# A change to a kernel

A Trainium2 kernel in Tile. Each change is traced through the code before it is run; then its result is given, and at the end why.

## The inputs

From the reference program:

~~~python
D_MODEL = 1024
BATCH = 1
SEQ = 128
DEPTH = 1
DEC_BATCH = 1
DEC_SEQ = 512
PAST_LEN = 128
GRID_W = 64
D_A = 512
NH_A = 4
DH_A = D_A // NH_A
CHUNK = 128
D_B = 512
CONV_W = 31
D_FF = 2816
FFN_CONV = 3
N_MOD = 6
SPLIT_SIZES = (D_A, D_A, D_A, D_A, NH_A, NH_A, NH_A, NH_A, 2 * D_B, D_MODEL, D_MODEL)
IN_COLS = 4 * D_A + 4 * NH_A + 2 * D_B + 2 * D_MODEL
FORGET_BIAS = 3.0
EPS = 1e-6
kernel_name = "hybrid_mlstm_conformer_dit_step"
_first_inputs = setup_inputs
_narrow_inputs = setup_inputs
~~~

The reference program's inputs, by name, type and shape:

~~~text
x_prompt: float32 [1, 128, 1024]
x_sample: float32 [1, 512, 1024]
c: float32 [1, 1024]
state_C: float32 [1, 1, 2, 4, 128, 128]
state_n: float32 [1, 1, 2, 4, 128]
state_m: float32 [1, 1, 2, 4]
c_ctx: float32 [1024]
w_ada: float32 [1, 1024, 6144]
b_ada: float32 [1, 6144]
norm1_g: float32 [1, 1024]
w_in: float32 [1, 1024, 5136]
b_in: float32 [1, 5136]
mlstm_norm_g: float32 [1, 512]
w_proj_a: float32 [1, 512, 1024]
conv_dw_w: float32 [1, 31, 512]
conv_dw_b: float32 [1, 512]
conv_ln_g: float32 [1, 512]
conv_ln_b: float32 [1, 512]
w_proj_b: float32 [1, 512, 1024]
w_out: float32 [1, 1024, 1024]
norm2_g: float32 [1, 1024]
w_up: float32 [1, 1024, 5632]
ffn_dw_w: float32 [1, 3, 3, 2816]
ffn_dw_b: float32 [1, 2816]
w_down: float32 [1, 2816, 1024]
final_norm_g: float32 [1024]
~~~

## The kernel

This version passes the check below. Parts that the changes do not touch are left out, as marked.

~~~python
from contextlib import ExitStack
import numpy as np
import concourse.bass as bass
import concourse.tile as tile
from concourse import mybir
from concourse._compat import with_exitstack
F32 = mybir.dt.float32
F32R = mybir.dt.float32r
BF16 = mybir.dt.bfloat16
AF = mybir.ActivationFunctionType
ALU = mybir.AluOpType
P = 128
D = 1024
KD = D // P
NCTX = 128
NLAT = 512
T = NCTX + NLAT
TH = T // 2
NH = 4
NCH = T // P
CONV_W = 31
PADW = 15
TF = 656
D_FF = 2816
NF = D_FF // P
NFH = NF // 2
GRID_W = 64
ROWP = GRID_W + 1
NROW = NLAT // GRID_W
GF = NCTX + 1 + NROW * ROWP
EPS = 1e-6
QS = float(P) ** -0.5
BIG = 1e30
_COLS = {}
_n = 0
for _name, _w in [("c", 16), ("b_ada", 48), ("norm1_g", 8), ("b_q", 4), ("b_k", 4), ("b_o", 4), ("b_gi", 1),
                  ("b_gf", 1), ("b_ua", 4), ("b_ub", 4), ("b_ga", 8), ("b_gb", 8), ("mlstm_g", 4),
                  ("conv_b", 4), ("ln_g", 4), ("ln_b", 4), ("conv_w", 4 * CONV_W), ("norm2_g", 8),
                  ("ffn_b", NF), ("ffn_w", NF * 9), ("final_g", 8), ("m0", 1)]:
    _COLS[_name] = (_n, _n + _w)
    _n += _w
NCOLS = _n
NSEL = 128 + 128 + 4 + 8 + 8
NMASK = 2 * 128
ROUNDS = [list(range(6 * r, 6 * r + 6)) for r in range(3)]
LASTF = list(range(18, NF))
UPS = [list(range(0, 7)), list(range(7, 13)), list(range(13, 19)), list(range(19, NF))]
NPR = 3
FORMS = ["A11", "S1", "S2", "A12", "S3", "S4", "A22"]
READS = [("S1", "S3", "A22"), ("A11", "S2", "A12", "S3", "S4")]
FW_ = NPR * P
NA = 38
NA2 = 21
NAD = 4
HOLE = 600.0
NB = 15
NC2 = 11
SLACK = 450.0
ROOM = 400.0
COLD = 0.0
TL = 384
SLACK_FFN = -1000.0
MARGIN = 0.0
NFST = 256
NAD1 = 6
NST = 3
NWT = 3
FIRST = [("u", 0), ("u", 4), ("g", 0), ("k", 0)]
ORDER = [("u", 0), ("g", 0), ("k", 0), ("q", 0), ("k", 1), ("q", 1), ("u", 1), ("v", 0), ("u", 2), ("u", 3),
         ("k", 2), ("q", 2), ("k", 3), ("q", 3), ("v", 1), ("o", 0), ("o", 1), ("o", 2), ("o", 3)]
BRANCH = [(w[0], int(w[1])) for w in
          "g0 g1 a0 a1 g2 a2 g3 a3 b0 b1 g4 a4 b2 g5 a5 b3 g6 a6 b4 g7 a7 b5 b6 b7".split()]
def _blocks():
    b = []
    held = {0: 2, 1: 3}
    for k in range(KD):
        b += [(nm, k, m) for nm, m in FIRST]
    for nm, m in ORDER:
        if nm == "v":
            held[len(b) // GB] = len(b) // GB + NWT
            held[len(b) // GB + 1] = 0
            b += [("v", k, 2 * m + i) for k in range(KD) for i in range(2)]
# ... lines 83 to 86 left out
    for nm, m in BRANCH:
# ... lines 88 to 94 left out
    for nm in ("upA", "upB"):
# ... lines 96 to 98 left out
    for i, fs in enumerate(UPS):
# ... lines 100 to 102 left out
        if i < len(ROUNDS):
            ev, od_ = ROUNDS[i][0::2], ROUNDS[i][1::2]
            for q in range(4):
                pairs[len(b) // GB] = (i, q)
                for m in (2 * q + 1, 2 * q):
                    n = [("dn", k, m) for k in ev] + [("dn", k, m) for k in od_]
                    b += n + n[:GB - len(n)]
        else:
            for nm, npre in (("dnA", 3), ("dnB", 0)):
                b += [(nm, f, m) for m in range(npre) for f in LASTF[:-1]]
                b += [(nm, LASTF[-1], m) for m in range(npre)]
                b += [(nm, f, m) for m in range(npre, 8) for f in LASTF]
    return b, held, pairs
GB = 8
BLOCKS, HELD, PAIRS = _blocks()
NSTART = 2
NGRP = -(-len(BLOCKS) // GB)
UNITS = []
for _g in range(NGRP):
    if _g in PAIRS:
        UNITS += [("f", _g, _j) for _j in range(len(FORMS))]
    elif _g - 1 not in PAIRS:
        UNITS.append(("c", _g, 0))
UNIT_AT = {_u: _i for _i, _u in enumerate(UNITS)}
class _Timed:
    def __init__(self, eng, order, key):
        self._eng, self._order, self._key = eng, order, key
    def __getattr__(self, name):
        fn = getattr(self._eng, name)
        def call(*args, **kw):
            ops = [a for a in (*args, *kw.values()) if hasattr(a, "tensor")]
            if self._key == "V":
                self._order.before(ops)
            self._order.issue(self._key, name, ops, args, kw)
            return fn(*args, **kw)
        return call
class _Order:
    LAT = 150.0
    SETS = {AF.Sqrt: 0, AF.Exp: 1, AF.Tanh: 1, AF.Ln: 2, AF.Gelu_apprx_tanh: 3}
    def __init__(self):
        self.free = {"Q": 1700.0}
        self.ready = {}
        self.side = []
        self.bg = {}
        self.line = None
        self.filling = False
        self.table = None
        self.hold = False
        self.slack = SLACK
        self.used = {}
        self.rings = {}
        self.avail = {}
    @property
    def now(self):
        return self.free.get("PE", 0.0)
    @staticmethod
    def _size(ap):
        n = 1
        for d in ap.shape[1:]:
            n *= d
        return n
    def cost(self, key, name, ops, args, kw):
        n = self._size(ops[0])
        if key == "PE":
            n = self._size(ops[2])
            if name == "transpose":
                return n / 1.2
            if ops[2].tensor.dtype == F32:
                return n / (2.4 if kw.get("tile_position") is not None else 0.6) + 10
            return n / 2.4 + 3 if n >= 256 or ops[2].tensor.dtype == BF16 else 213.0
        points = sum(57 for a in ops[1:] if self._size(a) == 1 < n)
        if key == "S":
            f = ([a for a in (*args, *kw.values()) if isinstance(a, AF)] or [AF.Copy])[0]
            c = 51 + n / 1.2 + 93 * ("accum_out" in kw) + 45 * (f != AF.Copy) + (48 if points else 0)
            if f in self.SETS and self.SETS[f] != self.table:
                self.table = self.SETS[f]
                c += 1283
            return c
        if key == "V":
            fast = name in ("tensor_scalar", "tensor_copy", "memset")
            if name == "reciprocal":
                return 70 + 6.2 * n
            return 70 + points + n / (1.92 if fast else 0.96)
        if key == "G":
            return 70 + n * 1.1
        return ops[0].shape[0] * n * 4 / 360.0
    def issue(self, key, name, ops, args, kw):
        out, ins = ops[0], ops[1:]
        acc = kw.get("accum_out")
        t = max([self.free.get(key, 0.0)] + [self.ready.get(a.tensor.name, 0.0) for a in ins if a is not acc])
        if key == "Q":
            t = max(t, self.now)
        t = max(t, self.avail.pop(out.tensor.name, 0.0))
        if key in ("V", "S", "G"):
            t = max(t, self.ready.get(out.tensor.name, 0.0) - self.LAT)
        t += self.cost(key, name, ops, args, kw) * (2 if key == "PE" and t < COLD else 1)
        self.free[key] = t
        done = t + (2000.0 if key == "Q" else self.LAT)
        for a in (out,) if acc is None else (out, acc):
            self.ready[a.tensor.name] = done
        for a in ops:
            self.used[a.tensor.name] = max(done, self.used.get(a.tensor.name, 0.0))
        if self.line is not None and key in ("V", "S", "G"):
            self.line[0] = max(self.line[0], done)
    def ring(self, key, tile_, bufs):
        names = self.rings.setdefault(key, [])
        names.append(tile_.tensor.name)
        if len(names) > bufs:
            self.avail[names[-1]] = self.used.get(names[-1 - bufs], 0.0)
        return tile_
    def force(self, t):
        while not t[2]:
            self._go(t)
    def before(self, ops):
        while self.idle_work() and not self.filling:
            t = max(self.ready.get(a.tensor.name, 0.0) for a in ops[1:] or ops)
            if t < self.free.get("V", 0.0) + HOLE:
                break
            self.fill()
    def spawn(self, gen):
        t = [0.0, gen, False]
        self.side.append(t)
        self._go(t)
        return t
    def _go(self, t):
        outer, self.line = self.line, t
        t[0] = self.now
        try:
            wait = next(t[1])
            t[0] = max(t[0] if wait is None else wait, self.now + 50.0)
        except StopIteration:
            t[2] = True
            self.side.remove(t)
        self.line = outer
    def until(self, *tiles):
        while True:
            t = max(self.ready.get(a.tensor.name, 0.0) for a in tiles) + MARGIN
            if t <= self.now:
                return
            yield t
    def room(self, key):
        while self.free.get(key, 0.0) > self.now + ROOM:
            yield self.free[key] - ROOM
    def step(self):
        for t in list(self.side):
            if not t[2] and t[0] <= self.now:
                self._go(t)
        while self.idle_work() and self.free.get("V", 0.0) < self.now + (SLACK if min(self.bg) < 20 else self.slack):
            self.fill()
    def finish_one(self):
        first = min((s for s in self.side if s is not self.line), key=lambda s: s[0])
        self.free["PE"] = max(self.now, first[0])
        self._go(first)
        self.step()
    def finish(self, *tasks):
        for t in tasks:
            while not t[2]:
                self.finish_one()
    def idle_work(self):
        return any(lane < 20 or not self.hold for lane in self.bg)
    def later(self, tag, fn, lane=0):
        self.bg.setdefault(lane, []).append((tag, fn))
    def fill(self):
        outer, self.line = self.line, None
        self.filling = True
        lane = min(self.bg, key=lambda k: k // 10)
        work = self.bg.pop(lane)
        work.pop(0)[1]()
        if work:
            self.bg[lane] = work
        self.line = outer
        self.filling = False
    def waits(self, tag):
        return any(t == tag for work in self.bg.values() for t, _ in work)
    def need(self, tag):
        while self.waits(tag):
            self.fill()
@with_exitstack
def tile_trunk(
# ... lines 282 to 290 left out
    ada2_d: bass.AP,
    w_d: bass.AP,
    cst_d: bass.AP,
    yT: bass.AP,
    ocst: bass.AP,
    om: bass.AP,
):
    nc = tc.nc
    od = _Order()
    V, S, G, PE, Q = (_Timed(e, od, k) for e, k in ((nc.vector, "V"), (nc.scalar, "S"), (nc.gpsimd, "G"),
                                                    (nc.tensor, "PE"), (nc.sync, "Q")))
    cp = ctx.enter_context(tc.tile_pool(name="cp", bufs=1))
    ap = ctx.enter_context(tc.tile_pool(name="ap", bufs=NA))
    sp = ctx.enter_context(tc.tile_pool(name="sp", bufs=NST))
    wp = ctx.enter_context(tc.tile_pool(name="wp", bufs=NWT))
    sm = ctx.enter_context(tc.tile_pool(name="sm", bufs=2))
    pools = {}
    def psum_pools(nmm, nps, banks):
        if pools:
            pools["stack"].close()
        pools["stack"] = st = ExitStack()
        pools["nmm"], pools["nps"], pools["banks"] = nmm, nps, banks
        od.rings.clear()
        pools["mm"] = st.enter_context(tc.tile_pool(name=f"mm{nmm}", bufs=nmm, space=bass.MemoryType.PSUM))
        pools["ps"] = st.enter_context(tc.tile_pool(name=f"ps{nps}", bufs=nps, space=bass.MemoryType.PSUM))
    psum_pools(2, 4, 2)
    ctx.enter_context(tc.manual_schedule())
    first = ExitStack()
    adp = first.enter_context(tc.tile_pool(name="adp", bufs=2 * NAD1))
    def A(shape, dt=F32, name="a"):
        return ap.tile(shape, dt, tag="A", name=name)
    def small(shape, name):
        if shape[1] >= 64:
            return A(shape, name=name)
        return sm.tile(shape, F32, tag=name, name=name)
    def mm_ps():
        if pools["banks"] == 1:
            return mm_bank(), mm_bank()
        return od.ring("mm", pools["mm"].tile([P, 2, 512], F32, tag="mm", name="mm"), pools["nmm"])
    def mm_bank():
        return od.ring("mm", pools["mm"].tile([P, 512], F32, tag="mm", name="mm"), pools["nmm"])
    def bank(pt, h):
        return pt[h][:, 0:TH] if isinstance(pt, tuple) else pt[:, h, 0:TH]
    def ps():
        return od.ring("ps", pools["ps"].tile([P, 512], F32, tag="ps", name="ps"), pools["nps"])
    def halves(t):
        return t[:, 0:T].rearrange("p (h n) -> p h n", h=2)
    HALF = [slice(0, TH), slice(TH, T)]
    cols = cp.tile([P, NCOLS], F32, name="cols")
    sel = cp.tile([P, NSEL], F32, name="sel")
# ... lines 341 to 343 left out
    def col(name, i=0):
        a = _COLS[name][0] + i
        return cols[:, a:a + 1]
    def colr(name):
        a, b = _COLS[name]
        return cols[:, a:b]
    bidx = {b: i for i, b in enumerate(BLOCKS)}
    stage = {}
    ready = {}
    lines = {}
    live = {}
    raws = {}
    def load(g, must=True):
        if g in stage or g in ready or g in raws or g >= NGRP:
            return
        while len(live) >= NST:
            if not must:
                return
            od.force(next(t for t in lines.values() if not t[2]))
        t = od.ring("st", sp.tile([P, GB * P], F32, tag="st", name="wst"), NST)
        n = 2 * FW_ if g in PAIRS or g - 1 in PAIRS else GB * P
        Q.dma_start(t[:, 0:n], w_d[g, :, 0:n])
        stage[g] = t
        live[g] = 1 if n == GB * P else len(READS[g not in PAIRS])
    def prep(g):
        if g in ready or g >= NGRP:
            return
        load(g)
        src = stage.pop(g)
        hi = od.ring("wh", wp.tile([P, GB * P], F32R, tag="wh", name="wh"), NWT)
        lo = od.ring("wl", wp.tile([P, GB * P], F32R, tag="wl", name="wl"), NWT)
        def parts():
            yield from od.until(src)
            S.activation(hi, src, AF.Copy)
            yield
            V.tensor_sub(lo, src, hi.bitcast(F32))
            live.pop(g)
        ready[g] = (hi, lo)
        lines[g] = od.spawn(parts())
    sums_, form_at = {}, {}
    def prep_form(g, j):
        u = ("f", g, j)
        if u in form_at:
            return
        for gg in (g, g + 1):
            if gg not in raws:
                load(gg)
                raws[gg] = stage.pop(gg)
        t2, t1 = raws[g], raws[g + 1]
        a21, a22, a11, a12 = t2[:, 0:FW_], t2[:, FW_:2 * FW_], t1[:, 0:FW_], t1[:, FW_:2 * FW_]
        tag = ("wh", "wl")[UNIT_AT[u] % 2]
        w = od.ring(tag, wp.tile([P, GB * P], F32R, tag=tag, name=tag), NWT)
        hi, lo = w[:, 0:FW_], w[:, 512:512 + FW_]
        nm = FORMS[j]
        def parts():
            yield from od.until(t1, t2)
            if nm[0] == "A":
                src = {"A11": a11, "A12": a12, "A22": a22}[nm]
            else:
                while nm in ("S2", "S4") and (g, {"S2": "S1", "S4": "S2"}[nm]) not in sums_:
                    yield
                src = sums_[g, nm] = A([P, FW_], name="sf")
                if nm == "S1":
                    V.tensor_add(src, a21, a22)
                else:
                    x, y = {"S2": (sums_.get((g, "S1")), a11), "S3": (a11, a21), "S4": (a12, sums_.get((g, "S2")))}[nm]
                    V.tensor_sub(src, x, y)
                if nm in ("S2", "S4"):
                    sums_.pop((g, {"S2": "S1", "S4": "S2"}[nm]))
                if nm in ("S3", "S4"):
                    sums_.pop((g, nm))
                yield
            S.activation(hi, src, AF.Copy)
            yield
            V.tensor_sub(lo, src, hi.bitcast(F32))
            for gg in (g, g + 1):
                if nm in READS[gg - g]:
                    live[gg] -= 1
                    if not live[gg]:
                        live.pop(gg)
        if nm == "A22":
            raws.pop(g), raws.pop(g + 1)
        form_at[u] = (hi, lo)
        lines[u] = od.spawn(parts())
    def ahead(i):
        room = 2 * NWT
        while i < len(UNITS):
            kind, g, j = UNITS[i]
            room -= 2 if kind == "c" else 1
            if room < 0:
                break
            if kind == "c":
                prep(g)
            else:
                prep_form(g, j)
            i += 1
        n = 0
        while i < len(UNITS) and n < NST - 1:
            kind, g, j = UNITS[i]
            for gg in (g,) if kind == "c" else (g, g + 1):
                if n < NST - 1 and gg not in raws:
                    load(gg, False)
                    n += 1
            i += 1 if kind == "c" else len(FORMS) - j
    def form(g, j):
        u = ("f", g, j)
        ahead(UNIT_AT[u])
        od.force(lines.pop(u))
        return form_at[u]
    state = {"g": -1}
    def W(b, width=P):
# ... lines 455 to 468 left out
        hi, lo = ready[g]
        return hi[:, o * P:o * P + width], lo[:, o * P:o * P + width]
    def three(out, whl, xhl, first, last, shared=0, again=False):
        (wh, wl), (xh, xl) = whl, xhl
        for i, (o, s) in enumerate(out):
# ... lines 474 to 482 left out
        od.step()
    def mtile(mat, m, ks, xs, pt=None, first=True, last=True):
        pt = mm_ps() if pt is None else pt
        outs = [(bank(pt, h), HALF[h]) for h in range(2)]
        for i, k in enumerate(ks):
            three(outs, W((mat, k, m)), xs[i], first and i == 0, last and i == len(ks) - 1)
        return pt
    def views(pt, t, rows=slice(0, P)):
        if isinstance(pt, list):
            return [(a[rows], t[:, s]) for a, s in pt]
        if isinstance(pt, tuple):
            return [(bank(pt, h)[rows], t[:, HALF[h]]) for h in range(2)]
        return [(pt[rows, :, 0:TH], halves(t))]
    def split(src, name, hi=None, lo=None):
        hi = A([P, T], F32R, name + "h") if hi is None else hi
        lo = A([P, T], F32R, name + "l") if lo is None else lo
        S.activation(hi, src, AF.Copy)
        V.tensor_sub(lo, src, hi.bitcast(F32))
        return hi, lo
    ones32 = cp.tile([P, 32], F32, name="ones32")
    V.memset(ones32, 1.0)
    epsc = cp.tile([P, 1], F32, name="epsc")
    V.memset(epsc, EPS)
    bgrp = T // 4
    def colsum_into(pc, tile_, n, first, last):
        for g in range(4):
            PE.matmul(pc[32 * g:32 * g + 32, 0:n], lhsT=ones32, rhs=tile_[:, g * n:(g + 1) * n],
                      start=first, stop=last, tile_position=(0, 32 * g))
    def bcast(r, n):
        out = []
        for h in range(2):
            pt = ps()
            for j in range(2):
                g = 2 * h + j
                PE.matmul(pt[:, j * n:(j + 1) * n], lhsT=sel[:, 256 + g:257 + g].to_broadcast([P, P]), rhs=r,
                          start=True, stop=True)
            out.append(pt[:, 0:2 * n])
        return out
    def rstd(src, w, scale, name):
        y = small([P, w], name + "y")
        S.activation(y, src, AF.Sqrt, scale=scale, bias=epsc)
        v = small([P, w], name + "v")
        V.tensor_scalar(v, src, scale, EPS, op0=ALU.mult, op1=ALU.add)
        V.reciprocal(y, y)
        t = small([P, w], name + "t")
        V.tensor_mul(t, y, y)
        V.scalar_tensor_tensor(t, t, -0.5, v, op0=ALU.mult, op1=ALU.mult)
        V.scalar_tensor_tensor(y, t, 1.5, y, op0=ALU.add, op1=ALU.mult)
        return y
    def sqrt_table():
        t = small([P, 1], "warm")
        S.activation(t, epsc, AF.Sqrt)
# ... lines 535 to 543 left out
    def ada1_load(j):
        t = [adp.tile([P, 4, 256], F32, tag="ad1", name="adst") for _ in range(2)]
        for i in range(2):
            Q.dma_start(t[i], ada1_d[j, :, 4 * i:4 * i + 4, :])
        adst[j] = t
# ... lines 549 to 565 left out
    sc_pad = cp.tile([P, KD, 32], F32, name="sc_pad")
    V.memset(sc_pad, 0.0)
    V.tensor_scalar(sc_pad[:, :, 0:2], th.rearrange("p (k c) -> p k c", c=2), 0.5, None, op0=ALU.mult)
    mods = cp.tile([P, 48, 2], F32, name="mods")
    sc1p = cp.tile([P, 8], F32, name="sc1p")
    V.tensor_scalar(sc1p, colr("b_ada")[:, 8:16], 1.0, None, op0=ALU.add)
    halfc = cp.tile([P, 40], F32, name="halfc")
    HC = {}
    o = 0
    for nm in ("b_ua", "b_ub", "b_o", "mlstm_g", "ln_g", "ln_b", "b_ga", "b_gb"):
# ... lines 576 to 580 left out
    def hcol(name, i):
        return halfc[:, HC[name] + i:HC[name] + i + 1]
    a1 = cp.tile([P, 8, 2], F32, name="a1")
# ... lines 584 to 644 left out
        for i, (nm, m) in enumerate(FIRST):
# ... lines 646 to 648 left out
    def tile_of(nm, m):
        return pu[FIRST.index((nm, m))] if (nm, m) in FIRST else mtile(nm, m, range(KD), hs)
# ... lines 651 to 653 left out
        for src, dst in views(pa, y):
# ... lines 655 to 657 left out
        for src, dst in views(pb, t):
# ... lines 659 to 663 left out
    def glu_out(m, t, y, g):
        yield from od.until(t)
        V.scalar_tensor_tensor(g[:, 0:NCTX], t[:, 0:NCTX], 1.0, y[:, 0:NCTX], op0=ALU.add, op1=ALU.mult)
        V.scalar_tensor_tensor(g[:, NCTX + PADW:T + PADW], t[:, NCTX:T], 1.0, y[:, NCTX:T],
                               op0=ALU.add, op1=ALU.mult)
        add_conv(m, g)
    z = [None] * 4
    MID = CONV_W // 2
    def conv_tap(m, g, j):
        d = j - MID
        w = col("conv_w", m * CONV_W + j)
        if d == 0:
            z[m] = A([P, TF], name="z")
            S.activation(z[m], g, AF.Identity, scale=w, bias=col("conv_b", m))
        else:
            a, b = max(0, -d), TF - max(0, d)
            V.scalar_tensor_tensor(z[m][:, a:b], g[:, a + d:b + d], w, z[m][:, a:b],
                                   op0=ALU.mult, op1=ALU.add)
    def add_conv(m, g):
        for j in [MID] + [j for j in range(CONV_W) if j != MID]:
            od.later("conv", lambda m=m, g=g, j=j: conv_tap(m, g, j), 10 + m % 2)
        conv_in.append(m)
    conv_in = []
    modp = cp.tile([P, 32, 2, 2], F32, name="modp")
    cb = []
    def ada_cond():
        for c in range(2):
            for i in range(2):
                t = A2([P, 512], name="cb")
                Q.dma_start(t, crow_d[c:c + 1, 512 * i:512 * i + 512].to_broadcast([P, 512]))
                e = A2([P, 512], name="cbt")
                S.activation(e, t, AF.Tanh, scale=0.5)
                cb.append(t)
                od.later("cond", lambda t=t, e=e: V.scalar_tensor_tensor(t, e, 1.0, t, op0=ALU.add, op1=ALU.mult), 20)
    adq = {}
    def ada_load(n):
        if n < 64:
            t, i = divmod(n, 2)
            st = adp2.tile([P, 512], F32, tag="ad", name="ad")
            Q.dma_start(st, ada2_d[t, :, 512 * i:512 * i + 512])
            adq[n] = st
    def ada_tile(n, c):
        t, i = divmod(n, 2)
        if n not in adq:
            ada_load(n)
        st = adq[n]
        junk = sm.tile([P, 512], BF16, tag="junk", name="junk", bufs=2)
        V.scalar_tensor_tensor(junk, st, 0.5, cb[2 * c + i], op0=ALU.mult, op1=ALU.mult,
                               accum_out=modp[:, t, i, c:c + 1])
        if c == 1:
            adq.pop(n)
            ada_load(n + NAD)
    def ada_done(a, b):
        V.tensor_add(mods[:, 16 + a:16 + b, :], modp[:, a:b, 0, :], modp[:, a:b, 1, :])
        V.tensor_add(mods[:, 16 + a:16 + b, :], mods[:, 16 + a:16 + b, :],
                     colr("b_ada")[:, 16 + a:16 + b].unsqueeze(2).to_broadcast([P, b - a, 2]))
    mid = ExitStack()
    mc = mid.enter_context(tc.tile_pool(name="mc", bufs=1))
    bp = mid.enter_context(tc.tile_pool(name="bp", bufs=NB))
    cp2 = mid.enter_context(tc.tile_pool(name="cp2", bufs=NC2))
    vp = mid.enter_context(tc.tile_pool(name="vp", bufs=2 * NCH))
    P1 = P + 1
    def B(shape, name):
        return bp.tile(shape, F32, tag="B", name=name)
    def C2(shape, name):
        return cp2.tile(shape, F32, tag="C", name=name)
    kT = {}
    qT = {}
    bqs = cp.tile([P, 4], F32, name="bqs")
    V.tensor_scalar(bqs, colr("b_q"), QS, None, op0=ALU.mult)
    def kq_tile(nm, m):
        pt = tile_of(nm, m)
        t = A([P, T], name=nm)
        for src, dst in views(pt, t):
            if nm == "k":
                S.activation(dst, src, AF.Identity, bias=col("b_k", m))
            else:
                S.activation(dst, src, AF.Identity, scale=QS, bias=bqs[:, m:m + 1])
        (kT if nm == "k" else qT)[m] = t
# ... lines 743 to 745 left out
    for p in range(2):
        for c in range(NCH):
            t = vp.tile([P, 2, P1], F32, tag="v", name="va")
# ... lines 749 to 751 left out
    def v_tile(p):
        for c in range(NCH):
            o = mm_ps()[:, 0, 0:256]
            tok = slice(c * P, (c + 1) * P)
            for k in range(KD):
                three([(o, slice(0, 256))], (hs[k][0][:, tok], hs[k][1][:, tok]), W(("v", k, 2 * p), 256),
                      k == 0, k == KD - 1)
            V.tensor_tensor(va[p, c][:, :, 0:P], o.rearrange("p (a b) -> p a b", a=2),
                            vb[:, 256 * p:256 * p + 256].rearrange("p (a b) -> p a b", a=2), op=ALU.add)
        vdone.append(p)
    GR = 64
    FW, BW = slice(0, 4), slice(32, 36)
    ca = mc.tile([P, NCH, P], F32, name="ca")
    ej = mc.tile([P, NCH, GR], F32, name="ej")
    decb = mc.tile([P, 8, NCH], F32, name="decb")
    ones64 = mc.tile([GR, P], F32, name="ones64")
    V.memset(ones64, 1.0)
    MR = A([P, T], F32R, name="MR")
    IR = A([P, T], F32R, name="IR")
    def gates(pg):
        gi = A([GR, T], name="gi")
        for src, dst in views(pg, gi, slice(0, GR)):
            S.activation(dst, src, AF.Identity, bias=col("b_gi")[0:GR])
        az = A([GR, T], name="az")
        for src, dst in views(pg, az, slice(GR, P)):
            S.activation(dst, src, AF.Abs, bias=col("b_gf")[GR:P])
        lf = A([GR, T], name="lf")
        for src, dst in views(pg, lf, slice(GR, P)):
            V.tensor_scalar(dst, src, col("b_gf")[GR:P], 0.0, op0=ALU.add, op1=ALU.min)
        S.activation(az, az, AF.Exp, scale=-1.0)
        S.activation(az, az, AF.Ln, bias=1.0)
# ... lines 783 to 791 left out
        M = A([GR, T], name="M")
# ... lines 793 to 842 left out
        for src, dst in ((M, MR), (inter, IR)):
# ... lines 844 to 860 left out
    Ca = mc.tile([P, 8, P + 1], F32, name="Ca")
# ... lines 862 to 864 left out
    maskb = mc.tile([P, 2, 4, P], BF16, name="maskb")
    for d in range(2):
        V.tensor_copy(maskb[:, d], mk0[:, d * P:(d + 1) * P].unsqueeze(1).to_broadcast([P, 4, P]))
    identb = mc.tile([P, P], BF16, name="identb")
    V.tensor_copy(identb, ident)
    selM = mc.tile([P, 8], F32R, name="selM")
# ... lines 871 to 874 left out
    PR = {}
# ... lines 876 to 919 left out
    def scan(p, d):
# ... lines 921 to 923 left out
        row = 32 * d
        def pre(c, last):
            V.tensor_mul(E[c][:, d], kq[c][:, 1], E[c][:, d])
            if last:
                return None
            kw = C2([P, 2, P], "kw")
            for i, h in enumerate(hd):
                S.activation(kw[:, i, :], kq[c][:, 0, i, :], AF.Copy, scale=ca[:, c, GR + row + h:GR + row + h + 1])
            return kw
        kw = pre(order[0], False)
        for n, c in enumerate(order):
# ... lines 935 to 956 left out
            rd = sm.tile([P, 2], F32, tag="rd", name="rd", bufs=4)
# ... lines 958 to 975 left out
    def square(p, c):
        yield from od.until(hf_[p, c])
        sq = C2([P, 2, P], "hsq")
        for i in range(2):
            S.activation(sq[:, i, :], hf_[p, c][:, i, :], AF.Square, accum_out=sa_[p][:, c, i:i + 1])
# ... lines 981 to 983 left out
        while not all(t[2] for t in t_sq[p]):
# ... lines 985 to 987 left out
        while any(h not in sgo for h in hd):
# ... lines 989 to 1028 left out
    def conv_norm():
        while len(conv_in) < 4 or od.waits("conv"):
            yield
        yield from od.until(*z)
# ... lines 1033 to 1059 left out
        while not all(t[2] for t in ts_):
# ... lines 1061 to 1066 left out
        S.activation(z[m], z[m], AF.Identity, scale=hcol("ln_g", m), bias=hcol("ln_b", m))
# ... lines 1068 to 1075 left out
        hi, lo = zs[m] = A([P, T], F32R, "zh"), A([P, T], F32R, "zl")
# ... lines 1077 to 1081 left out
    def gate_tile(nm, m):
        pt = mtile(nm, m, range(KD), hs)
        t = A2([P, T], name=nm) if m in (2, 3) else A([P, T], name=nm)
        for src, dst in views(pt, t):
            S.activation(dst, src, AF.Tanh, scale=0.5, bias=hcol("b_" + nm, m))
        sgt[nm, m] = t
    def o_tile(m):
        pt = mtile("o", m, range(KD), hs)
        t = A([P, T], name="sgo")
        S.activation(halves(t), pt[:, :, 0:TH], AF.Tanh, scale=0.5, bias=hcol("b_o", m))
        S.activation(t, t, AF.Identity, scale=hcol("mlstm_g", m), bias=hcol("mlstm_g", m))
        sgo[m] = t
    t_gates = t_ml = None
    for nm, m in ORDER:
# ... lines 1096 to 1107 left out
    mg = []
    ap2 = adp2 = None
    def A2(shape, dt=F32, name="b"):
        return ap2.tile(shape, dt, tag="B", name=name)
    def close_mid():
        nonlocal ap2, adp2
        od.finish(t_ml)
        od.finish(*t_ho)
        mid.close()
        ap2 = ctx.enter_context(tc.tile_pool(name="ap2", bufs=NA2))
        adp2 = ctx.enter_context(tc.tile_pool(name="adp2", bufs=NAD))
        ada_cond()
        for n in range(NAD):
            ada_load(n)
        for n in range(64):
            tag = ("g1", "m2", "m2", "g2")[n // 16]
            for c in range(2):
                od.later(tag, lambda n=n, c=c: ada_tile(n, c), 20)
# ... lines 1126 to 1128 left out
    def project(m, nm, src):
        pt = mtile(nm, m, range(4), src)
        t = sgt["ga" if nm == "pa" else "gb", m]
        for src, dst in views(pt, t):
            V.scalar_tensor_tensor(dst, dst, 1.0, src, op0=ALU.add, op1=ALU.mult)
    for nm, m in BRANCH:
        if nm == "g":
# ... lines 1136 to 1149 left out
    def pieces(s):
        return [(c, max(a, s.start), min(b, s.stop)) for c, a, b in ((0, 0, NCTX), (1, NCTX, T))
                if max(a, s.start) < min(b, s.stop)]
    def mhalf(mat, m, ks, xs, s, pt=None, first=True, last=True):
        pt = mm_bank()[:, 0:s.stop - s.start] if pt is None else pt
        for i, k in enumerate(ks):
            three([(pt, s)], W((mat, k, m)), xs[i], first and i == 0, last and i == len(ks) - 1)
        return pt
    def residual(xj, pt, gate, s):
        for c, a, b in pieces(s):
            V.scalar_tensor_tensor(xj[:, a:b], pt[:, a - s.start:b - s.start], gate[:, c:c + 1], xj[:, a:b],
                                   op0=ALU.mult, op1=ALU.add)
# ... lines 1162 to 1166 left out
    def square_sum(m, s, sums, name):
        sq = A([P, s.stop - s.start], name=name)
        S.activation(sq, x2[m][:, s], AF.Square)
        if m in (0, KD - 1):
            sums.append(sq)
            return
        yield from od.until(sq)
        V.tensor_add(sums[0], sums[0], sq)
    def sums_in(sums, adds, n):
        while not all(t[2] for t in adds):
            yield
        pc = ps()
        for i in range(2):
            yield from od.until(sums[i])
            colsum_into(pc, sums[i], n, i == 0, i == 1)
        return pc[:, 0:n]
    def bcast_part(r):
        pt = ps()
        n = r.shape[1]
        for g in range(4):
            PE.matmul(pt[:, g * n:(g + 1) * n], lhsT=sel[:, 256 + g:257 + g].to_broadcast([P, P]), rhs=r,
                      start=True, stop=True)
        return pt[:, 0:4 * n]
    a2 = cp.tile([P, 8, 2], F32, name="a2")
# ... lines 1191 to 1208 left out
        while not all(t[2] for t in ts_):
            yield
        od.hold = h == 0
# ... lines 1212 to 1226 left out
    g1h = cp.tile([P, 8, 2], F32, name="g1h")
# ... lines 1228 to 1247 left out
    def lat_rows(t):
        return t[:, NCTX + 1:GF].rearrange("p (r w) -> p r w", w=ROWP)
    acts = {}
    def ffn_tap(f, g, acc, i):
        L0 = NCTX + 1
        dh, dw = TAPS[i]
        off = dh * ROWP + dw
        if dh == 0:
            a, b = max(0, -dw), GF - max(0, dw)
        else:
            a, b = max(L0, L0 - dh * ROWP), min(GF, GF - dh * ROWP)
            b = min(b, GF - off)
        V.scalar_tensor_tensor(acc[:, a:b], g[:, a + off:b + off], col("ffn_w", 9 * f + 4 + 3 * dh + dw),
                               acc[:, a:b], op0=ALU.mult, op1=ALU.add)
    TAPS = [(0, 0)] + [(dh, dw) for dh in (0, -1, 1) for dw in (-1, 0, 1) if dh or dw]
    accs = {}
    t_act = {}
    def ffn_gate(f, pgt):
        od.need(("ffn", f - 2))
        g = gb_[f % 2]
        S.activation(g[:, 0:NCTX], bank(pgt, 0)[:, 0:NCTX], AF.Copy)
        S.activation(lat_rows(g)[:, 0:3, 0:GRID_W], bank(pgt, 0)[:, NCTX:TH].rearrange("p (r w) -> p r w", w=GRID_W), AF.Copy)
        S.activation(lat_rows(g)[:, 3:8, 0:GRID_W], bank(pgt, 1).rearrange("p (r w) -> p r w", w=GRID_W), AF.Copy)
        accs[f] = acc = A([P, TF], name="acc")
        S.activation(acc[:, 0:GF], g[:, 0:GF], AF.Identity, scale=col("ffn_w", 9 * f + 4), bias=col("ffn_b", f))
        for i in range(1, 9):
            od.later(("ffn", f), lambda i=i: ffn_tap(f, g, acc, i), f % 2)
    def ffn_out(f, pvt):
        while od.waits(("ffn", f)):
            yield
        acc = accs.pop(f)
        yield from od.until(acc)
        ge = A([P, T], name="ge")
        S.activation(ge[:, 0:NCTX], acc[:, 0:NCTX], AF.Gelu_apprx_tanh)
        S.activation(ge[:, NCTX:T].rearrange("p (r w) -> p r w", w=GRID_W), lat_rows(acc)[:, :, 0:GRID_W],
                     AF.Gelu_apprx_tanh)
        yield
        for src, dst in views(pvt, ge):
            V.tensor_mul(dst, dst, src)
        if f in LASTF:
            hi, lo = A2([P, T], F32R, "ah"), A2([P, T], F32R, "al")
            yield
            S.activation(hi, ge, AF.Copy)
            yield
            V.tensor_sub(lo, ge, hi.bitcast(F32))
            acts[f] = (hi, lo)
            return
        yield
        yield from pair_forms(f, ge)
    xf, ges, xlive = {}, {}, [0]
    def x_form(p, nm, src):
        if xlive[0] < (NA2 if g2_in else NA2 - 4):
            t = A2([P, 2, TH], F32R, "xf")
            xlive[0] += 1
            xa2.append(p // 3)
        else:
            t = A([P, 2, TH], F32R, "xf")
        S.activation(t[:, 0, :], src, AF.Copy)
        yield
        V.tensor_sub(t[:, 1, :], src, t[:, 0, :].bitcast(F32))
        xf[p, nm] = (t[:, 0, :], t[:, 1, :])
    xa2, g2_in = [], []
    def pair_forms(f, ge):
        p = f // 2
        b1, b2 = ge[:, HALF[0]], ge[:, HALF[1]]
        if f % 2 == 0:
            t = A([P, 2, TH], name="tf")
            V.tensor_sub(t[:, 0, :], b2, b1)
            ges[p] = (ge, t)
            yield from x_form(p, "B11", b1)
            yield from x_form(p, "T1", t[:, 0, :])
            return
        while (p, "T1") not in xf:
            yield
        ge0, t = ges.pop(p)
        u = A([P, 2, TH], name="tg")
        V.tensor_sub(t[:, 1, :], b2, t[:, 0, :])
        V.tensor_sub(u[:, 0, :], b2, ge0[:, HALF[1]])
        V.tensor_sub(u[:, 1, :], b1, t[:, 1, :])
        for nm, src in (("T2", t[:, 1, :]), ("B21", b1), ("T3", u[:, 0, :]), ("B22", b2), ("T4", u[:, 1, :])):
            yield from x_form(p, nm, src)
    def ffn_act(f, pvt):
        t_act[f] = od.spawn(ffn_out(f, pvt))
    def ffn_tile(f):
        ffn_gate(f, mtile("up", f, range(KD), h2))
        if f - 2 in t_act:
            od.finish(t_act[f - 2])
        ffn_act(f, mtile("up", NF + f, range(KD), h2))
    def act(f):
        od.finish(t_act[f])
        return acts[f]
    def dn(fn, mat, m, fs, *args, **kw):
        pt = kw.pop("pt", None)
        first, last = kw.pop("first", True), kw.pop("last", True)
        for i, f in enumerate(fs):
            pt = fn(mat, m, [f], [act(f)], *args, pt=pt, first=first and i == 0, last=last and i == len(fs) - 1)
        return pt
    od.slack = SLACK_FFN
    first3 = [0, NF, 1]
    pts = [mm_ps() for _ in first3]
    for h in range(2):
        mat, rng = ("upA", "upB")[h], HALF[h]
        for j in range(KD):
            while (h, j) not in h2_in:
                od.finish_one()
            for pt, m in zip(pts[:2], first3):
                mhalf(mat, m, [j], [h2[j]], rng, pt=bank(pt, h), first=j == 0, last=j == KD - 1)
        if h == 1:
            ffn_gate(0, pts[0])
            ffn_act(0, pts[1])
        mhalf(mat, 1, range(KD), h2, rng, pt=bank(pts[2], h))
    ffn_gate(1, pts[2])
    ffn_act(1, mtile("up", NF + 1, range(KD), h2))
    dn_groups = {v: g for g, v in PAIRS.items()}
    def dn_round(r):
        fs = ROUNDS[r]
        for f in fs:
            od.finish(t_act[f])
        if r == 0:
            od.need("g2")
            g2_in.append(True)
        for q in range(4):
            g, m1, m2 = dn_groups[r, q], 2 * q, 2 * q + 1
            pa, pb, pd = (mm_bank()[:, 0:TH] for _ in range(3))
            for pt, wn, xn, opens, outs in (
                    (pa, "A11", "B11", True, [(m1, 0)]),
                    (pb, "S1", "T1", True, [(m2, 1)]),
                    (pa, "S2", "T2", False, [(m1, 1)]),
                    (pd, "A12", "B21", True, [(m1, 0)]),
                    (pa, "S3", "T3", False, [(m2, 1)]),
                    (pb, "S4", "B22", False, [(m1, 1)]),
                    (pa, "A22", "T4", False, [(m2, 0)])):
                hi, lo = form(g, FORMS.index(wn))
                for i in range(NPR):
                    o = slice(i * P, (i + 1) * P)
                    three([(pt, slice(0, TH))], (hi[:, o], lo[:, o]), xf[fs[2 * i] // 2, xn],
                          opens and i == 0, i == NPR - 1, again=not opens)
                form_at.pop(("f", g, FORMS.index(wn)))
                for m, h in outs:
                    residual(x2[m], pt, g2c[:, m, :], HALF[h])
        for k in [k for k in xf if k[0] // 3 == r]:
            xf.pop(k)
        n = xa2.count(r)
        xlive[0] -= n
        xa2[:] = [v for v in xa2 if v != r]
    for i, fs in enumerate(UPS):
        for f in fs[2:] if i == 0 else fs:
            ffn_tile(f)
        if i < len(ROUNDS):
            dn_round(i)
    ks = LASTF
    PARTS = [slice(0, TL), slice(TL, T)]
    def final(h, sums, adds):
        s = PARTS[h]
        n = (s.stop - s.start) // 4
        pc = yield from sums_in(sums, adds, n)
        r3 = rstd(pc, n, 1.0 / D, "rs")
        yield
        yield from od.until(r3)
        rb = bcast_part(r3)
        if h == 0:
            for j in range(KD):
                V.scalar_tensor_tensor(x2[j][:, s], x2[j][:, s], col("final_g", j), rb, op0=ALU.mult, op1=ALU.mult)
                Q.dma_start(yT[j, :, s], x2[j][:, s])
                yield
            return
        for j in range(0, KD, 2):
            t = A([P, 2, 4 * n], name="yo")
            for i in range(2):
                V.scalar_tensor_tensor(t[:, i, :], x2[j + i][:, s], col("final_g", j + i), rb,
                                       op0=ALU.mult, op1=ALU.mult)
            Q.dma_start(yT[j:j + 2, :, s].rearrange("j p n -> p j n"), t)
# ... lines 1420 to 1435 left out
def _columns(v):
    v = np.asarray(v)
    r = v.reshape(-1, v.shape[-1] // P, P)
    return np.transpose(r, (2, 0, 1)).reshape(P, -1)
def _layout(inputs):
# ... lines 1441 to 1448 left out
    at = 0
    for nm, w in (("q", 512), ("k", 512), ("v", 512), ("o", 512), ("if", 4), ("ff", 4), ("ib", 4), ("fb", 4),
                  ("u", 1024), ("ga", 1024), ("gb", 1024)):
# ... lines 1452 to 1454 left out
    def put(name, v):
        s = _COLS[name]
        cols[:, s[0]:s[1]] = v
# ... lines 1458 to 1460 left out
    for nm in ("q", "k", "o", "ga", "gb"):
# ... lines 1462 to 1512 left out
    for nm, key in (("wo", "w_out"), ("up", "w_up"), ("dn", "w_down")):
# ... lines 1514 to 1517 left out
    for i, (nm, k, m) in enumerate(BLOCKS):
        w[i] = mats[nm][k * P:(k + 1) * P, m * P:(m + 1) * P]
    a["w"] = np.ascontiguousarray(np.transpose(w.reshape(NGRP, GB, P, P), (0, 2, 1, 3))).reshape(NGRP, P, GB * P)
    C = f["state_C"][0, 0].reshape(8, P, P)
# ... lines 1522 to 1524 left out
_INS = ["xT", "cols", "crow", "sel", "mask", "vbias", "ada1", "ada2", "w", "cst"]
_OUTS = [("yT", (KD, P, T)), ("ocst", (P, 8, P + 1)), ("om", (64, 1))]
def kernel(**inputs):
# ... lines 1528 to 1532 left out
    for name in _INS:
        a = np.ascontiguousarray(lay[name])
        arrays[f"in_{name}"] = a
        args.append(nc.dram_tensor(f"in_{name}", a.shape, mybir.dt.from_np(a.dtype), kind="ExternalInput").ap())
    for name, shape in _OUTS:
        args.append(nc.dram_tensor(f"out_{name}", shape, F32, kind="ExternalOutput").ap())
# ... lines 1539 to 1552 left out
~~~

## The check

Each version is built for the chip and then run in the instruction-level simulator with its race detector on. The run must end, and the outputs must be finite and agree with the reference within bounds. A version can fail by a data race, a semaphore race, a deadlock, NaN or inf, wrong values, a read of memory that it has not written, or a refusal by the build. The simulator fills memory that was never written with NaN and refuses most reads of bytes that still belong to an earlier tile. Tile gives a tile its slot at its first write; tiles of one tag take their slots in the order in which the code first writes them, while other ready work may be reordered; a deadlock over slots is found when the kernel is built.

## Change 1, to the kernel above

~~~diff
--- before.py
+++ after.py
@@ -42,9 +42,9 @@
 NCOLS = _n
 NSEL = 128 + 128 + 4 + 8 + 8
 NMASK = 2 * 128
-ROUNDS = [list(range(6 * r, 6 * r + 6)) for r in range(3)]
-LASTF = list(range(18, NF))
-UPS = [list(range(0, 7)), list(range(7, 13)), list(range(13, 19)), list(range(19, NF))]
+ROUNDS = [list(range(6 * r, 6 * r + 6)) for r in range(2)]
+LASTF = list(range(12, NF))
+UPS = [list(range(0, 7)), list(range(7, 13)), list(range(13, NF))]
 NPR = 3
 FORMS = ["A11", "S1", "S2", "A12", "S3", "S4", "A22"]
 READS = [("S1", "S3", "A22"), ("A11", "S2", "A12", "S3", "S4")]
@@ -60,6 +60,7 @@
 COLD = 0.0
 TL = 384
 SLACK_FFN = -1000.0
+ROUND_SLACK = -3000.0
 MARGIN = 0.0
 NFST = 256
 NAD1 = 6
@@ -123,6 +124,8 @@
         UNITS += [("f", _g, _j) for _j in range(len(FORMS))]
     elif _g - 1 not in PAIRS:
         UNITS.append(("c", _g, 0))
+TWICE = {_g for _g in range(NGRP) if all(nm == "up" and m % NF >= 2 for nm, k, m in BLOCKS[_g * GB:_g * GB + GB])}
+SLOTS = ["wf"] * 4 + ["wh", "wl"] * 3
 UNIT_AT = {_u: _i for _i, _u in enumerate(UNITS)}
 class _Timed:
     def __init__(self, eng, order, key):
@@ -148,7 +151,7 @@
         self.filling = False
         self.table = None
         self.hold = False
-        self.slack = SLACK
+        self.slack = self.tap_slack = SLACK
         self.used = {}
         self.rings = {}
         self.avail = {}
@@ -190,14 +193,16 @@
         out, ins = ops[0], ops[1:]
         acc = kw.get("accum_out")
         t = max([self.free.get(key, 0.0)] + [self.ready.get(a.tensor.name, 0.0) for a in ins if a is not acc])
-        if key == "Q":
+        if key in ("Q", "R"):
             t = max(t, self.now)
+        if key == "R":
+            t = max(t, self.ready.get(out.tensor.name, 0.0))
         t = max(t, self.avail.pop(out.tensor.name, 0.0))
         if key in ("V", "S", "G"):
             t = max(t, self.ready.get(out.tensor.name, 0.0) - self.LAT)
         t += self.cost(key, name, ops, args, kw) * (2 if key == "PE" and t < COLD else 1)
         self.free[key] = t
-        done = t + (2000.0 if key == "Q" else self.LAT)
+        done = t + {"Q": 2000.0, "R": 6000.0}.get(key, self.LAT)
         for a in (out,) if acc is None else (out, acc):
             self.ready[a.tensor.name] = done
         for a in ops:
@@ -247,7 +252,7 @@
         for t in list(self.side):
             if not t[2] and t[0] <= self.now:
                 self._go(t)
-        while self.idle_work() and self.free.get("V", 0.0) < self.now + (SLACK if min(self.bg) < 20 else self.slack):
+        while self.idle_work() and self.free.get("V", 0.0) < self.now + (self.tap_slack if min(self.bg) < 20 else self.slack):
             self.fill()
     def finish_one(self):
         first = min((s for s in self.side if s is not self.line), key=lambda s: s[0])
@@ -297,8 +302,8 @@
 ):
     nc = tc.nc
     od = _Order()
-    V, S, G, PE, Q = (_Timed(e, od, k) for e, k in ((nc.vector, "V"), (nc.scalar, "S"), (nc.gpsimd, "G"),
-                                                    (nc.tensor, "PE"), (nc.sync, "Q")))
+    V, S, G, PE, Q, GQ = (_Timed(e, od, k) for e, k in ((nc.vector, "V"), (nc.scalar, "S"), (nc.gpsimd, "G"),
+                                                        (nc.tensor, "PE"), (nc.sync, "Q"), (nc.gpsimd, "R")))
     cp = ctx.enter_context(tc.tile_pool(name="cp", bufs=1))
     ap = ctx.enter_context(tc.tile_pool(name="ap", bufs=NA))
     sp = ctx.enter_context(tc.tile_pool(name="sp", bufs=NST))
@@ -315,7 +320,7 @@
         pools["ps"] = st.enter_context(tc.tile_pool(name=f"ps{nps}", bufs=nps, space=bass.MemoryType.PSUM))
     psum_pools(2, 4, 2)
     ctx.enter_context(tc.manual_schedule())
-    first = ExitStack()
+    first, last = ExitStack(), ctx.enter_context(ExitStack())
     adp = first.enter_context(tc.tile_pool(name="adp", bufs=2 * NAD1))
     def A(shape, dt=F32, name="a"):
         return ap.tile(shape, dt, tag="A", name=name)
@@ -375,12 +380,22 @@
         def parts():
             yield from od.until(src)
             S.activation(hi, src, AF.Copy)
+            if g in TWICE:
+                S.activation(lo, src, AF.Copy, scale=-1.0)
+                live.pop(g)
+                GQ.dma_start(lo, w_d[g], accum_op=ALU.add)
+                return
             yield
             V.tensor_sub(lo, src, hi.bitcast(F32))
             live.pop(g)
         ready[g] = (hi, lo)
         lines[g] = od.spawn(parts())
     sums_, form_at = {}, {}
+    wf = []
+    CAPS = {"wh": NWT, "wl": NWT, "wf": 4}
+    def slot(u):
+        r, q = PAIRS[u[1]]
+        return SLOTS[(q * len(FORMS) + u[2]) % len(SLOTS)]
     def prep_form(g, j):
         u = ("f", g, j)
         if u in form_at:
@@ -391,9 +406,10 @@
                 raws[gg] = stage.pop(gg)
         t2, t1 = raws[g], raws[g + 1]
         a21, a22, a11, a12 = t2[:, 0:FW_], t2[:, FW_:2 * FW_], t1[:, 0:FW_], t1[:, FW_:2 * FW_]
-        tag = ("wh", "wl")[UNIT_AT[u] % 2]
-        w = od.ring(tag, wp.tile([P, GB * P], F32R, tag=tag, name=tag), NWT)
-        hi, lo = w[:, 0:FW_], w[:, 512:512 + FW_]
+        tag = slot(u)
+        w = od.ring(tag, (wf[0] if tag == "wf" else wp).tile([P, 2 * FW_ if tag == "wf" else GB * P], F32R, tag=tag,
+                                                             name=tag), CAPS[tag])
+        hi, lo = w[:, 0:FW_], w[:, FW_:2 * FW_]
         nm = FORMS[j]
         def parts():
             yield from od.until(t1, t2)
@@ -414,8 +430,13 @@
                     sums_.pop((g, nm))
                 yield
             S.activation(hi, src, AF.Copy)
-            yield
-            V.tensor_sub(lo, src, hi.bitcast(F32))
+            if nm[0] == "A":
+                S.activation(lo, src, AF.Copy, scale=-1.0)
+                gg, o = {"A11": (g + 1, 0), "A12": (g + 1, FW_), "A22": (g, FW_)}[nm]
+                GQ.dma_start(lo, w_d[gg, :, o:o + FW_], accum_op=ALU.add)
+            else:
+                yield
+                V.tensor_sub(lo, src, hi.bitcast(F32))
             for gg in (g, g + 1):
                 if nm in READS[gg - g]:
                     live[gg] -= 1
@@ -426,12 +447,14 @@
         form_at[u] = (hi, lo)
         lines[u] = od.spawn(parts())
     def ahead(i):
-        room = 2 * NWT
+        room = dict(CAPS)
         while i < len(UNITS):
             kind, g, j = UNITS[i]
-            room -= 2 if kind == "c" else 1
-            if room < 0:
+            tags = ("wh", "wl") if kind == "c" else (slot(UNITS[i]),)
+            if any(not room[t] for t in tags) or kind == "f" and not wf:
                 break
+            for t in tags:
+                room[t] -= 1
             if kind == "c":
                 prep(g)
             else:
@@ -1115,7 +1138,7 @@
         od.finish(*t_ho)
         mid.close()
         ap2 = ctx.enter_context(tc.tile_pool(name="ap2", bufs=NA2))
-        adp2 = ctx.enter_context(tc.tile_pool(name="adp2", bufs=NAD))
+        adp2 = last.enter_context(tc.tile_pool(name="adp2", bufs=NAD))
         ada_cond()
         for n in range(NAD):
             ada_load(n)
@@ -1285,7 +1308,7 @@
         for src, dst in views(pvt, ge):
             V.tensor_mul(dst, dst, src)
         if f in LASTF:
-            hi, lo = A2([P, T], F32R, "ah"), A2([P, T], F32R, "al")
+            hi, lo = act_tile([P, T], "ah"), act_tile([P, T], "al")
             yield
             S.activation(hi, ge, AF.Copy)
             yield
@@ -1295,13 +1318,15 @@
         yield
         yield from pair_forms(f, ge)
     xf, ges, xlive = {}, {}, [0]
+    def act_tile(shape, name, r=None):
+        if xlive[0] < (NA2 if g2_in else NA2 - 4):
+            xlive[0] += 1
+            if r is not None:
+                xa2.append(r)
+            return A2(shape, F32R, name)
+        return A(shape, F32R, name)
     def x_form(p, nm, src):
-        if xlive[0] < (NA2 if g2_in else NA2 - 4):
-            t = A2([P, 2, TH], F32R, "xf")
-            xlive[0] += 1
-            xa2.append(p // 3)
-        else:
-            t = A([P, 2, TH], F32R, "xf")
+        t = act_tile([P, 2, TH], "xf", p // 3)
         S.activation(t[:, 0, :], src, AF.Copy)
         yield
         V.tensor_sub(t[:, 1, :], src, t[:, 0, :].bitcast(F32))
@@ -1342,7 +1367,7 @@
         for i, f in enumerate(fs):
             pt = fn(mat, m, [f], [act(f)], *args, pt=pt, first=first and i == 0, last=last and i == len(fs) - 1)
         return pt
-    od.slack = SLACK_FFN
+    od.slack = SLACK
     first3 = [0, NF, 1]
     pts = [mm_ps() for _ in first3]
     for h in range(2):
@@ -1363,9 +1388,6 @@
         fs = ROUNDS[r]
         for f in fs:
             od.finish(t_act[f])
-        if r == 0:
-            od.need("g2")
-            g2_in.append(True)
         for q in range(4):
             g, m1, m2 = dn_groups[r, q], 2 * q, 2 * q + 1
             pa, pb, pd = (mm_bank()[:, 0:TH] for _ in range(3))
@@ -1393,8 +1415,16 @@
     for i, fs in enumerate(UPS):
         for f in fs[2:] if i == 0 else fs:
             ffn_tile(f)
+            if not wf and not od.waits("g2") or f == UPS[0][-2]:
+                od.need("g2")
+                if not wf:
+                    g2_in.append(True)
+                    last.close()
+                    wf.append(ctx.enter_context(tc.tile_pool(name="wf", bufs=4)))
         if i < len(ROUNDS):
+            od.tap_slack = ROUND_SLACK
             dn_round(i)
+            od.tap_slack = SLACK
     ks = LASTF
     PARTS = [slice(0, TL), slice(TL, T)]
     def final(h, sums, adds):
~~~

### Trace

1. Hunks in order.
- `ROUNDS` 3→2 rounds, `LASTF` = 12..21, `UPS` three lists: changes `BLOCKS`, `PAIRS`, `UNITS`.
- `ROUND_SLACK`; `TWICE` (groups of up tiles with `m % NF >= 2`); `SLOTS` (10 tags).
- `_Order`: `tap_slack`, key "R": trace-order model only.
- `GQ` on `nc.gpsimd`; ExitStack `last`.
- `prep`: for `TWICE`, `lo` = ACT copy with scale -1, then an accumulating DMA from `w_d[g]`.
- `slot`, `CAPS`, `prep_form`: tags wf/wh/wl, `lo` at column 384, the same DMA for A-forms.
- `ahead`: room per tag.
- `adp2` moves into `last`.
- `act_tile` for `ah`/`al`/`xf`: pools ap2 (21) and ap (38).
- `od.slack`; `need("g2")` moves into the UPS loop; `last.close()`; pool `wf`, bufs=4.

2. Is the accumulating DMA legal? It is issued on `nc.gpsimd`. The Trainium skill, "DMA: Bandwidth & Descriptors", ties both accumulate and cast to SWDGE on GpSimd, and states that a float32r destination always casts. Here `lo` is F32R in SBUF and `w_d` is F32, so one DMA both accumulates and casts. The engine is right for each feature; on the combination the Trainium skill does not say. Shapes: `lo` [128,1024] against `w_d[g]` [128,1024]; forms [128,384] against `w_d[gg, :, o:o + FW_]`. A build refusal remains a possibility, not a finding.

3. Is the source the same data as `src`? `a11` = `t1[:, 0:FW_]`, `t1 = raws[g + 1]`, map `(g + 1, 0)`. `a12` = `t1[:, FW_:2*FW_]`, map `(g + 1, FW_)`. `a22` = `t2[:, FW_:2*FW_]`, map `(g, FW_)`. All three match the bytes loaded by `Q.dma_start(t[:, 0:n], w_d[g, :, 0:n])`. `TWICE` groups are "up" only, never pair groups, so `n` = 1024 and the staged tile is fully written.

4. What value lands in `lo`? `S.activation(lo, src, AF.Copy, scale=-1.0)` writes round(-w) under the same F32R output as `hi`, which equals -hi for symmetric rounding. The DMA adds w: lo = w - hi, as `tensor_sub` gave before. If the write of F32R does not round, lo = 0 and hi = w. Wrong if the cast rounds the source before the add, giving lo = 0 with a rounded hi: a loss of precision on the up and A-form weights only.

5. Is the read-modify-write ordered? The DMA page warns that an accumulate beside another access of the same bytes loses data. Accesses of `lo`: ACT write, DMA, then PE reads. All are traced on one tile, and Tile derives write-after-write and read-after-write waits from the tile's history. In `prep`, the DMA is issued in the same generator step as `hi`, then `return`. In `prep_form`, `form` runs `od.force(lines.pop(u))` before returning `form_at[u]`, so the DMA is traced before any matmul. `W`'s force is left out. In a form tile `hi` (columns 0:384) and `lo` (384:768) are disjoint. GpSimd neighbours: descriptor generation can be held off by DVE two-port ops, a delay only.

6. Staging counts. `live.pop(g)` follows both ACT reads of `src`; the DMA reads DRAM, not `src`. The loop `for gg in (g, g + 1)` still runs after either branch: group g counts S1, S3, A22 = 3, group g+1 counts 5, as `READS` sets. The removed `V.tensor_sub` carried the read of `src` and `hi`; the two ACT reads keep `src` alive in its place.

7. Slot rings. Index `(q*7 + j) % 10`. q=0: j0–3 wf, j4 wh, j5 wl, j6 wh. q=1: indices 7,8,9 → wl, wh, wl; 10–13 → wf ×4. q=2: 14–19 wh/wl ×3, 20 → wf. q=3: 21–23 wf, 24–27 wh, wl, wh, wl. `ahead(i)` starts with full caps at the unit being consumed and stops when a tag has no room, so from unit i onward at most 4 wf, 3 wh, 3 wl tiles are open. A new tile therefore reuses the slot of a unit before i, whose matmuls are already traced. Example, q=1 j=0: wl, wh, wl, wf×4, wh, wl, wh, stop at index 17 (wl). First writes come from `parts` generators; ACT writes `hi` first in each. If a later form of a tag were written before an earlier one, both still lie inside the window of at most `CAPS[tag]` tiles, so a slot exists for each.

8. Does `wf[0]` exist at first use? `kind == "f" and not wf` breaks `ahead`. `f == UPS[0][-2]` is f=5, which the loop `fs[2:]` = 2..6 reaches, so `wf` is open before `dn_round(0)`. At f=5 with `wf` already open, `od.need("g2")` finds nothing. `form_at[u]` is set by `ahead(UNIT_AT[u])` since the first unit always has room.

9. `last.close()`. `need("g2")` drains lane 20 through `ada_tile(63, 1)`; `ada_load(n + NAD)` does nothing for n+4 ≥ 64. All `ad` tiles are read before the close. `adp2` opens after `ap2`, so it is the newest of the printed SBUF pools. PSUM pools and anything opened in the lines left out after `close_mid` are not visible. The name `last` is shadowed only by function parameters. `g2c` is read in `dn_round`, after g2 is drained; its definition is left out.

10. Space. `adp2`: 4 × 2048 = 8192 B per partition, freed. `wf`: 4 × 768 × 4 = 12288 B. Net growth 4096 B in the FFN phase. ap 38 × 2624 = 99712, sp 12288, wp 24576, ap2 21 × 2560 = 53760, wf 12288: 202624 B, plus `cp` and `sm`, against about 212992. Printed `cp` tiles come to about 6 KiB (`cols` ≈ 2 KiB, `sel` 1104, `sc_pad` 1024, `modp` 512, `mods` 384) and `junk` 2048. `gb_` and others are left out, so the total cannot be formed. The earlier phase held the `mid` pools (bp 15, cp2 11, vp 10 × 1032 B, mc ≈ 10 KiB) in the space later given to ap2 and adp2; the margin looks small but positive.

11. Activation tiles. Per round: 3 pairs × 7 forms = 21 `xf` tiles. Round 0 before `g2_in` caps ap2 at 17, leaving 4 for `cb`; overflow goes to ap. After `dn_round(0)`, `xlive` drops by the round's count. f=12 lies in `LASTF` and is spawned in UPS[1] before `dn_round(1)`: with `xlive` = 21 its `ah`/`al` go to ap, else to ap2 with no `xa2` entry, so the count stays after round 1. Then f=13..21 add 18 more: 20 ≤ 21, so the ap2 ring never holds more than 21 counted tiles. Previously 4 LASTF tiles; now `range(npre, 8) for f in LASTF` covers 10, and `ks = LASTF` follows. Down coverage: 0–5, 6–11, 12–21, all 22. Uncounted `ap2` users other than `cb` (`gate_tile` m=2,3, `cbt`, others left out) end before this phase on the printed lines. A slot deadlock is possible through unseen lines, not shown.

12. `ROUND_SLACK` only delays taps; `ffn_gate` keeps `od.need(("ffn", f - 2))` before reusing `gb_[f % 2]`. `ffn_out` spins on `od.waits`, and `finish_one` advances the model clock by 50 each pass until `step` fills, so the trace ends.

13. Weighing. No fault is certain on the printed lines. Possible, in order met: build refusal of accumulate plus cast into F32R or of space (steps 2, 10); slot deadlock at build (11); precision if the cast rounds first (4). The riskiest new access is the DMA read-modify-write of `lo`; it is closed by the preceding `S.activation(lo, ...)` on the same tile and by `od.force(lines.pop(u))` before the matmuls. The forecast is a pass, with a refusal at build the likeliest alternative.

Verdict before the run: it passes the check (chance of passing: 57 in 100).

### Result

The version passed the check. It also gave the right result on a Trainium2 chip.

## Why change 1 passed

A near version deadlocked:

~~~text
DeadlockException: Deadlock detected!
Tile ah_8339 (needed by I-8367, InstActivation from kernel.py::140) is waiting for a slot of tag 'B' of pool 'ap2' (bufs=21); all of that tag's slots are held by xf_7215, xf_7226, xf_7377, xf_7390, xf_7395, xf_7402, xf_7407, xf_7526, xf_7533, xf_7668, xf_7681, xf_7686, xf_7693, xf_7698, xf_7817, xf_7824, xf_8020, xf_8045, xf_8057, xf_8069, xf_8084.
Tile wst_8425 (needed by I-8426, InstDMACopy from kernel.py::140) is waiting for a slot of tag 'st' of pool 'sp' (bufs=3); all of that tag's slots are held by wst_8187, wst_8300, wst_8406.
If the tiles on a line above must be live at the same time, raise bufs= for their tag or give some of them another tag.
[cut]
~~~

From that version to this one:

~~~diff
--- before.py
+++ after.py
@@ -1309,5 +1309,5 @@
             V.tensor_mul(dst, dst, src)
         if f in LASTF:
-            hi, lo = A2([P, T], F32R, "ah"), A2([P, T], F32R, "al")
+            hi, lo = act_tile([P, T], "ah"), act_tile([P, T], "al")
             yield
             S.activation(hi, ge, AF.Copy)
@@ -1319,11 +1319,13 @@
         yield from pair_forms(f, ge)
     xf, ges, xlive = {}, {}, [0]
+    def act_tile(shape, name, r=None):
+        if xlive[0] < (NA2 if g2_in else NA2 - 4):
+            xlive[0] += 1
+            if r is not None:
+                xa2.append(r)
+            return A2(shape, F32R, name)
+        return A(shape, F32R, name)
     def x_form(p, nm, src):
-        if xlive[0] < (NA2 if g2_in else NA2 - 4):
-            t = A2([P, 2, TH], F32R, "xf")
-            xlive[0] += 1
-            xa2.append(p // 3)
-        else:
-            t = A([P, 2, TH], F32R, "xf")
+        t = act_tile([P, 2, TH], "xf", p // 3)
         S.activation(t[:, 0, :], src, AF.Copy)
         yield
~~~

The tightest place was the ring of tag 'B' in pool `ap2` (bufs=21). With `LASTF` starting at 12 and `UPS[1]` covering 7..12, `ffn_out(12)` is spawned before `dn_round(1)`. Round 1 holds 3 pairs × 7 forms = 21 `xf` tiles, which are read last by the matmuls of `dn_round(1)`.

The rule comes from the message: tiles of one tag that are live together must not outnumber `bufs`. In the near version `A2([P, T], F32R, "ah")` asked for a 22nd slot. The message shows `ah_8339` waiting while 21 `xf` tiles hold every slot. It does not name f; f=12 is likely. The waiting activation likely blocks ScalarE ahead of the copies that prepare round-1 weights, which fits `wst_8425` waiting on tag 'st'.

The passing version calls `act_tile([P, T], "ah")`. Its test `xlive[0] < (NA2 if g2_in else NA2 - 4)` sends the tile to `A(shape, F32R, name)` once 21 are counted.

The same `A2` line stood in the kernel before the change, where f=18 preceded `dn_round(2)`. The printed lines do not show what protected it; either the trace order placed that write after some `xf` tiles were released, or the cap in `x_form` had sent some of round 2's `xf` tiles to `ap`.

The chip run gave right values with the casting, accumulating DMA into `lo`.

The trace in hindsight. The forecast was right. Step 11 decided it: it found f=12 spawned before `dn_round(1)` and the fallback to `ap` at 21 counted tiles.

Step 9 is false at "The name `last` is shadowed only by function parameters": `dn` also binds a local variable of that name, in `first, last = kw.pop("first", True), kw.pop("last", True)`. It is local to `dn`, so `last.close()` is not affected.

Step 10's margin is not shown false by the printed lines: 202624 plus `cols` 487 × 4 = 1948, `sel` 1104, `sc_pad` 1024, `modp` 512, `mods` 384, `junk` 2048 is 209644, which is about 3,200 under about 212,800. The line that allocates `gb_` is left out, so its size and its pool are not known. The passing build shows that the pools fit.

The result settles the cast with accumulate (2), precision within the bounds (4), space (10) and slot deadlock (11). Steps 5, 9, 10 and 11 rested on left-out lines.

To carry over. When a change moves tiles into a phase where their tag's ring is already full, count the live tiles of that tag up to the point where the readers are issued. Check that the new allocation passes through the counter that diverts it to another pool.
